# Moving the deferred modulation GEMV steps (`mods`) out of the SSM block loop and into the conv/FNet section

A Trainium2 kernel in Tile, reviewed for correctness before it was run.

## The reference

~~~python
import jax, jax.numpy as jnp
from jax import lax
import numpy as np
D_MODEL = 1024
BATCH = 1
SEQ = 1024
DEPTH = 1
GRID_W = 64
CTX_LEN = 256
D_MIX = D_MODEL
N_GROUPS = 4
D_GROUP = D_MIX // N_GROUPS
CONV_WIDTH = 31
FNET_HEADS = 4
FNET_HEAD_DIM = D_GROUP // FNET_HEADS
NA_HEADS = 4
NA_HEAD_DIM = D_GROUP // NA_HEADS
NA_WIN_ROWS = 8
NA_WIN_COLS = 16
NA_QBLOCK_COLS = 16
NA_KBLOCK_COLS = NA_QBLOCK_COLS + NA_WIN_COLS
SSM_GROUP_CH = 16
SSM_GROUPS = D_GROUP // SSM_GROUP_CH
SSM_STATE = 64
D_FF = 4 * D_MODEL
EPS = 1e-6
COLS_CONV = 2 * D_GROUP
COLS_FNET = D_GROUP
COLS_NA = 3 * D_GROUP
COLS_SSM = D_GROUP
IN_COLS = COLS_CONV + COLS_FNET + COLS_NA + COLS_SSM
kernel_name = "hybrid_parallel_group_dit_block"
def rmsnorm(x, g):
    xf = x.astype(jnp.float32)
    y = xf * lax.rsqrt(jnp.mean(xf * xf, axis=-1, keepdims=True) + EPS)
    return (y * g.astype(jnp.float32)).astype(x.dtype)
def layernorm(x, g, b):
    xf = x.astype(jnp.float32)
    mu = jnp.mean(xf, axis=-1, keepdims=True)
    var = jnp.mean(jnp.square(xf - mu), axis=-1, keepdims=True)
    y = (xf - mu) * lax.rsqrt(var + EPS)
    return (y * g.astype(jnp.float32) + b.astype(jnp.float32)).astype(x.dtype)
def modulate(h, shift, scale):
    return h * (1 + scale) + shift
def group_rmsnorm(y, g):
    shp = y.shape
    yf = y.astype(jnp.float32).reshape(shp[:-1] + (N_GROUPS, D_GROUP))
    yf = yf * lax.rsqrt(jnp.mean(yf * yf, axis=-1, keepdims=True) + EPS)
    return (yf.reshape(shp) * g.astype(jnp.float32)).astype(y.dtype)
def split_cols(p):
    o1 = COLS_CONV
    o2 = o1 + COLS_FNET
    o3 = o2 + COLS_NA
    return p[..., :o1], p[..., o1:o2], p[..., o2:o3], p[..., o3:]
def conformer_conv(u, w_dw, b_dw, ln_g, ln_b, w_pw, b_pw):
    a, g = jnp.split(u, 2, axis=-1)
    v = a * jax.nn.sigmoid(g)
    v = lax.conv_general_dilated(
        v, w_dw[:, None, :], window_strides=(1,),
        padding=[(CONV_WIDTH // 2, CONV_WIDTH // 2)],
        dimension_numbers=("NWC", "WIO", "NWC"),
        feature_group_count=D_GROUP) + b_dw
    v = jax.nn.silu(layernorm(v, ln_g, ln_b))
    return v @ w_pw + b_pw
def fourier_mix(u, w_f, b_f):
    bsz, L, _ = u.shape
    uh = u.astype(jnp.float32).reshape(bsz, L, FNET_HEADS, FNET_HEAD_DIM)
    f = jnp.fft.fftn(uh, axes=(1, 3), norm="ortho").real
    return f.reshape(bsz, L, D_GROUP).astype(u.dtype) @ w_f + b_f
def neighbourhood_attention(q, k, v, kc, vc, rpb):
    bsz, L = q.shape[0], q.shape[1]
    rows = L // GRID_W
    wr = min(NA_WIN_ROWS, rows)
    ncb = GRID_W // NA_QBLOCK_COLS
    scale = NA_HEAD_DIM ** -0.5
    grid = lambda t: t.reshape(bsz, rows, GRID_W, NA_HEADS, NA_HEAD_DIM)
    qg, kg, vg = grid(q), grid(k), grid(v)
    r = jnp.arange(rows)
    row_start = jnp.clip(r - wr // 2, 0, rows - wr)
    row_idx = row_start[:, None] + jnp.arange(wr)
    j = jnp.arange(ncb)
    kcol_start = jnp.clip(j * NA_QBLOCK_COLS - NA_WIN_COLS // 2, 0, GRID_W - NA_KBLOCK_COLS)
    col_idx = kcol_start[:, None] + jnp.arange(NA_KBLOCK_COLS)
    row_sel = row_idx[:, None, :, None]
    col_sel = col_idx[None, :, None, :]
    kb = kg[:, row_sel, col_sel]
    vb = vg[:, row_sel, col_sel]
    qb = qg.reshape(bsz, rows, ncb, NA_QBLOCK_COLS, NA_HEADS, NA_HEAD_DIM)
    qcol = j[:, None] * NA_QBLOCK_COLS + jnp.arange(NA_QBLOCK_COLS)
    cstart = jnp.clip(qcol - NA_WIN_COLS // 2, 0, GRID_W - NA_WIN_COLS)
    kcol = col_idx[:, None, :]
    in_win = (kcol >= cstart[:, :, None]) & (kcol < cstart[:, :, None] + NA_WIN_COLS)
    dr = row_idx - r[:, None] + (NA_WIN_ROWS - 1)
    dc = jnp.clip(kcol - qcol[:, :, None] + (NA_WIN_COLS - 1), 0, 2 * NA_WIN_COLS - 2)
    bias = rpb[:, dr[:, None, None, :, None], dc[None, :, :, None, :]]
    s_loc = jnp.einsum("brjqhd,brjikhd->bhrjqik", qb, kb,
                       preferred_element_type=jnp.float32) * scale
    s_loc = s_loc + bias[None].astype(jnp.float32)
    s_loc = jnp.where(in_win[:, :, None, :], s_loc, jnp.float32(-1e30))
    s_ctx = jnp.einsum("brjqhd,bchd->bhrjqc", qb, kc,
                       preferred_element_type=jnp.float32) * scale
    n_loc = wr * NA_KBLOCK_COLS
    s = jnp.concatenate([s_loc.reshape(s_loc.shape[:5] + (n_loc,)), s_ctx], axis=-1)
    p = jax.nn.softmax(s, axis=-1).astype(v.dtype)
    p_loc = p[..., :n_loc].reshape(s_loc.shape)
    p_ctx = p[..., n_loc:]
    out = (jnp.einsum("bhrjqik,brjikhd->brjqhd", p_loc, vb)
           + jnp.einsum("bhrjqc,bchd->brjqhd", p_ctx, vc))
    return out.reshape(bsz, L, D_GROUP)
def context_attention(q, k, v):
    s = jnp.einsum("bqhd,bkhd->bhqk", q, k, preferred_element_type=jnp.float32) * NA_HEAD_DIM ** -0.5
    p = jax.nn.softmax(s, axis=-1).astype(v.dtype)
    out = jnp.einsum("bhqk,bkhd->bqhd", p, v)
    return out.reshape(q.shape[0], q.shape[1], D_GROUP)
def _scan_op(e1, e2):
    a1, b1 = e1
    a2, b2 = e2
    return a1 * a2, a2 * b1 + b2
def diag_scan(a_bar, bu, reverse):
    a = jnp.broadcast_to(a_bar, bu.shape)
    _, h = lax.associative_scan(_scan_op, (a, bu), axis=1, reverse=reverse)
    return h
def s5_bidirectional(u_x, u_c, a_re, a_im, log_dt, b_re, b_im, c_re, c_im, d_skip,
                     w_glu, b_glu, with_ctx_out):
    f32 = jnp.float32
    bsz, L, _ = u_x.shape
    n_ctx = u_c.shape[1]
    ux = u_x.astype(f32).reshape(bsz, L, SSM_GROUPS, SSM_GROUP_CH)
    uc = u_c.astype(f32).reshape(bsz, n_ctx, SSM_GROUPS, SSM_GROUP_CH)
    d = d_skip.astype(f32).reshape(SSM_GROUPS, SSM_GROUP_CH)
    uxc = ux.astype(jnp.complex64)
    ucc = uc.astype(jnp.complex64)
    y_x = d * ux
    y_c = d * uc
    for dirn, reverse in ((0, False), (1, True)):
        lam = lax.complex(a_re[dirn].astype(f32), a_im[dirn].astype(f32))
        dt = jnp.exp(log_dt[dirn].astype(f32))[:, None]
        a_bar = jnp.exp(lam * dt)
        b_bar = ((a_bar - 1) / lam)[..., None] * lax.complex(
            b_re[dirn].astype(f32), b_im[dirn].astype(f32))
        c_mat = lax.complex(c_re[dirn].astype(f32), c_im[dirn].astype(f32))
        h_c = diag_scan(a_bar, jnp.einsum("blgm,gpm->blgp", ucc, b_bar), reverse)
        h0 = h_c[:, 0] if reverse else h_c[:, -1]
        bu_x = jnp.einsum("blgm,gpm->blgp", uxc, b_bar)
        edge = -1 if reverse else 0
        bu_x = bu_x.at[:, edge].add(a_bar * h0)
        h_x = diag_scan(a_bar, bu_x, reverse)
        y_x = y_x + jnp.einsum("blgp,gmp->blgm", h_x, c_mat).real
        if with_ctx_out:
            y_c = y_c + jnp.einsum("blgp,gmp->blgm", h_c, c_mat).real
    def glu(y):
        z = y.reshape(y.shape[0], y.shape[1], D_GROUP).astype(u_x.dtype) @ w_glu + b_glu
        a, g = jnp.split(z, 2, axis=-1)
        return a * jax.nn.sigmoid(g)
    return glu(y_x), (glu(y_c) if with_ctx_out else None)
def squared_relu_mlp(h, w1, b1, w2, b2):
    return jnp.square(jax.nn.relu(h @ w1 + b1)) @ w2 + b2
def setup_inputs(seed: int = 0) -> dict:
    key = jax.random.key(seed)
    ks = iter(jax.random.split(key, 48))
    nrm = lambda shape, s: s * jax.random.normal(next(ks), shape, jnp.float32)
    Ld = DEPTH
    G, P, M = SSM_GROUPS, SSM_STATE, SSM_GROUP_CH
    n = jnp.arange(P, dtype=jnp.float32)
    return {
        "x": nrm((BATCH, SEQ, D_MODEL), 1.0),
        "c": nrm((BATCH, D_MODEL), 1.0),
        "ctx": nrm((BATCH, CTX_LEN, D_MODEL), 1.0),
        "c_ctx": nrm((D_MODEL,), 1.0),
        "w_mod": nrm((Ld, D_MODEL, 6 * D_MODEL), D_MODEL ** -0.5),
        "b_mod": nrm((Ld, 6 * D_MODEL), 0.02),
        "g_norm_mix": 1.0 + nrm((Ld, D_MODEL), 0.02),
        "w_in": nrm((Ld, D_MODEL, IN_COLS), D_MODEL ** -0.5),
        "conv_w_dw": nrm((Ld, CONV_WIDTH, D_GROUP), CONV_WIDTH ** -0.5),
        "conv_b_dw": nrm((Ld, D_GROUP), 0.02),
        "conv_ln_g": 1.0 + nrm((Ld, D_GROUP), 0.02),
        "conv_ln_b": nrm((Ld, D_GROUP), 0.02),
        "conv_w_pw": nrm((Ld, D_GROUP, D_GROUP), D_GROUP ** -0.5),
        "conv_b_pw": nrm((Ld, D_GROUP), 0.02),
        "fnet_w": nrm((Ld, D_GROUP, D_GROUP), D_GROUP ** -0.5),
        "fnet_b": nrm((Ld, D_GROUP), 0.02),
        "na_rpb": nrm((Ld, NA_HEADS, 2 * NA_WIN_ROWS - 1, 2 * NA_WIN_COLS - 1), 0.1),
        "ssm_a_re": -0.5 + nrm((Ld, 2, G, P), 0.01),
        "ssm_a_im": jnp.pi * n + nrm((Ld, 2, G, P), 0.01),
        "ssm_log_dt": jax.random.uniform(next(ks), (Ld, 2, G), jnp.float32,
                                         minval=float(np.log(1e-3)), maxval=float(np.log(1e-1))),
        "ssm_b_re": nrm((Ld, 2, G, P, M), (2 * M) ** -0.5),
        "ssm_b_im": nrm((Ld, 2, G, P, M), (2 * M) ** -0.5),
        "ssm_c_re": nrm((Ld, 2, G, M, P), P ** -0.5),
        "ssm_c_im": nrm((Ld, 2, G, M, P), P ** -0.5),
        "ssm_d": nrm((Ld, D_GROUP), 0.5),
        "ssm_w_glu": nrm((Ld, D_GROUP, 2 * D_GROUP), D_GROUP ** -0.5),
        "ssm_b_glu": nrm((Ld, 2 * D_GROUP), 0.02),
        "g_group": 1.0 + nrm((Ld, D_MIX), 0.02),
        "w_out": nrm((Ld, D_MIX, D_MODEL), D_MIX ** -0.5),
        "b_out": nrm((Ld, D_MODEL), 0.02),
        "g_norm_mlp": 1.0 + nrm((Ld, D_MODEL), 0.02),
        "w_ff1": nrm((Ld, D_MODEL, D_FF), D_MODEL ** -0.5),
        "b_ff1": nrm((Ld, D_FF), 0.02),
        "w_ff2": nrm((Ld, D_FF, D_MODEL), D_FF ** -0.5),
        "b_ff2": nrm((Ld, D_MODEL), 0.02),
        "g_final": 1.0 + nrm((D_MODEL,), 0.02),
    }
def reference(x, c, ctx, c_ctx, w_mod, b_mod, g_norm_mix, w_in,
              conv_w_dw, conv_b_dw, conv_ln_g, conv_ln_b, conv_w_pw, conv_b_pw,
              fnet_w, fnet_b, na_rpb,
              ssm_a_re, ssm_a_im, ssm_log_dt, ssm_b_re, ssm_b_im, ssm_c_re, ssm_c_im,
              ssm_d, ssm_w_glu, ssm_b_glu,
              g_group, w_out, b_out, g_norm_mlp, w_ff1, b_ff1, w_ff2, b_ff2, g_final):
    bsz, L, _ = x.shape
    n_ctx = ctx.shape[1]
    for l in range(DEPTH):
        ctx_out = l < DEPTH - 1
        mod_x = jax.nn.silu(c) @ w_mod[l] + b_mod[l]
        mod_c = jax.nn.silu(c_ctx) @ w_mod[l] + b_mod[l]
        sh1, sc1, gt1, sh2, sc2, gt2 = jnp.split(mod_x[:, None, :], 6, axis=-1)
        ch1, cc1, cg1, ch2, cc2, cg2 = jnp.split(mod_c, 6)
        px = modulate(rmsnorm(x, g_norm_mix[l]), sh1, sc1) @ w_in[l]
        pc = modulate(rmsnorm(ctx, g_norm_mix[l]), ch1, cc1) @ w_in[l]
        conv_x, fnet_x, qkv_x, ssm_x = split_cols(px)
        conv_c, fnet_c, qkv_c, ssm_c = split_cols(pc)
        qkv_x = qkv_x.reshape(bsz, L, 3, NA_HEADS, NA_HEAD_DIM)
        qkv_c = qkv_c.reshape(bsz, n_ctx, 3, NA_HEADS, NA_HEAD_DIM)
        y_conv_x = conformer_conv(conv_x, conv_w_dw[l], conv_b_dw[l], conv_ln_g[l],
                                  conv_ln_b[l], conv_w_pw[l], conv_b_pw[l])
        y_fnet_x = fourier_mix(fnet_x, fnet_w[l], fnet_b[l])
        y_na_x = neighbourhood_attention(qkv_x[:, :, 0], qkv_x[:, :, 1], qkv_x[:, :, 2],
                                         qkv_c[:, :, 1], qkv_c[:, :, 2], na_rpb[l])
        y_ssm_x, y_ssm_c = s5_bidirectional(
            ssm_x, ssm_c, ssm_a_re[l], ssm_a_im[l], ssm_log_dt[l], ssm_b_re[l], ssm_b_im[l],
            ssm_c_re[l], ssm_c_im[l], ssm_d[l], ssm_w_glu[l], ssm_b_glu[l], ctx_out)
        mix_x = jnp.concatenate([y_conv_x, y_fnet_x, y_na_x, y_ssm_x], axis=-1)
        out_x = group_rmsnorm(mix_x, g_group[l]) @ w_out[l] + b_out[l]
        x_mid = x + gt1 * out_x
        if ctx_out:
            y_conv_c = conformer_conv(conv_c, conv_w_dw[l], conv_b_dw[l], conv_ln_g[l],
                                      conv_ln_b[l], conv_w_pw[l], conv_b_pw[l])
            y_fnet_c = fourier_mix(fnet_c, fnet_w[l], fnet_b[l])
            y_na_c = context_attention(qkv_c[:, :, 0], qkv_c[:, :, 1], qkv_c[:, :, 2])
            mix_c = jnp.concatenate([y_conv_c, y_fnet_c, y_na_c, y_ssm_c], axis=-1)
            out_c = group_rmsnorm(mix_c, g_group[l]) @ w_out[l] + b_out[l]
            ctx_mid = ctx + cg1 * out_c
        hx = modulate(rmsnorm(x_mid, g_norm_mlp[l]), sh2, sc2)
        x = x_mid + gt2 * squared_relu_mlp(hx, w_ff1[l], b_ff1[l], w_ff2[l], b_ff2[l])
        if ctx_out:
            hc = modulate(rmsnorm(ctx_mid, g_norm_mlp[l]), ch2, cc2)
            ctx = ctx_mid + cg2 * squared_relu_mlp(hc, w_ff1[l], b_ff1[l], w_ff2[l], b_ff2[l])
    return rmsnorm(x, g_final)
_first_inputs = setup_inputs
def setup_inputs(seed=0):
    import zlib
    import numpy as np
    out = dict(_first_inputs(seed))
    spreads = {}
    factors = {'g_norm_mix': 5.588,
     'conv_b_dw': 7.34,
     'conv_ln_g': 8.0,
     'conv_ln_b': 8.0,
     'conv_b_pw': 6.857,
     'fnet_b': 8.0,
     'na_rpb': 8.0,
     'ssm_a_re': 8.0,
     'ssm_b_glu': 7.287,
     'g_group': 6.015,
     'b_out': 5.418,
     'g_norm_mlp': 3.408,
     'b_ff1': 4.191,
     'b_ff2': 8.0,
     'g_final': 2.992}
    for name, (base, spread) in spreads.items():
        noise = np.random.default_rng([zlib.crc32(name.encode()), seed]).standard_normal(out[name].shape)
        drawn = base * np.exp(spread * noise) if base else spread * noise
        out[name] = __import__('jax').numpy.asarray(drawn.astype(out[name].dtype))
    for name, factor in factors.items():
        out[name] = (out[name] * factor).astype(out[name].dtype)
    return out
_narrow_inputs = setup_inputs
def setup_inputs(seed=0):
    out = dict(_narrow_inputs(seed))
    wider = {'conv_b_dw': 3.24,
     'conv_ln_g': 5.72,
     'conv_ln_b': 5.85,
     'conv_b_pw': 5.14,
     'fnet_b': 3.44,
     'ssm_a_re': 12.0,
     'g_group': 3.22,
     'b_out': 3.3,
     'b_ff2': 9.01,
     'g_final': 3.34}
    for name, times in wider.items():
        mean = out[name].mean()
        out[name] = (mean + times * (out[name] - mean)).astype(out[name].dtype)
    return out
_drawn_inputs = setup_inputs
def setup_inputs(seed=0):
    import zlib
    import numpy as np
    out = dict(_drawn_inputs(seed))
    spreads = {}
    factors = {}
    for name, (base, spread) in spreads.items():
        noise = np.random.default_rng([zlib.crc32(name.encode()), seed]).standard_normal(out[name].shape)
        drawn = base * np.exp(spread * noise) if base else spread * noise
        out[name] = __import__('jax').numpy.asarray(drawn.astype(out[name].dtype))
    for name, factor in factors.items():
        out[name] = (out[name] * factor).astype(out[name].dtype)
    return out
~~~

## The kernel before

This version passed the check below.

Parts that the change does not touch are left out, as marked.

~~~python
from contextlib import ExitStack
import numpy as np
import concourse.bass as bass
import concourse.tile as tile
from concourse import mybir
F32 = mybir.dt.float32
F32R = mybir.dt.float32r
I32 = mybir.dt.int32
AF = mybir.ActivationFunctionType
ALU = mybir.AluOpType
AX = mybir.AxisListType
PSUM = bass.MemoryType.PSUM
DRAM = bass.MemoryType.DRAM
P = 128
T = 1024
H = 512
TC = 256
EPS = 1e-6
MAGIC = 12582912.0
TWO_PI = 6.2831845
PI_ = 3.14159225
NQ = 159
COLS = {}
# ... lines 24 to 30 left out
NCOLS = _n
CST = {}
# ... lines 33 to 37 left out
NCST = _n
def ap(t, off, pat):
    return bass.AP(tensor=t.tensor, offset=t.offset + off, ap=[list(p) for p in pat])
def body(tc, A, out, dbg=None):
    nc = tc.nc
    V, S, G, PE, SP = nc.vector, nc.scalar, nc.gpsimd, nc.tensor, nc.sync
# ... lines 44 to 46 left out
    NG, NS, NM, NF, NA = False, False, True, False, True
    es = ExitStack()
    def open_pool(name, side=None, space=None, stack=None):
# ... lines 50 to 56 left out
        return (stack or es).enter_context(tc.tile_pool(**kw))
# ... lines 58 to 75 left out
    def ps_tile(tag, name, n=512):
        return cur["pool"].tile([P, n], F32, name=name, tag=tag, bufs=cur["tags"][tag])
# ... lines 78 to 84 left out
    cols = clow.tile([P, NCOLS - 40], F32, name="cols")
    SP.dma_start(cols, A["cols"][:, 0:NCOLS - 40])
    colf = const.tile([P, 40], F32, name="colf")
    ident = const.tile([P, P], F32, name="ident")
    cst = clow.tile([P, NCST - P], F32, name="cst")
# ... lines 90 to 98 left out
    inv256 = clow.tile([P, P], F32, name="inv256")
    V.memset(inv256, 1.0 / 256)
    invc = const.tile([P, 2], F32, name="invc")
    V.memset(invc[:, 0:1], 1.0 / 1024)
    V.memset(invc[:, 1:2], 1.0 / 256)
    epsc = const.tile([P, 1], F32, name="epsc")
    V.memset(epsc, EPS)
    mod = clow.tile([P, 6, 8, 2], F32, name="mod")
    gsc = clow.tile([P, 8, 2], F32, name="gsc")
    gsc2 = clow.tile([P, 8], F32, name="gsc2")
    gb2 = clow.tile([P, 8], F32, name="gb2")
    sT = clow.tile([P, 8, 32], F32, name="sT")
    V.memset(sT, 0.0)
    cc = C("cc", 0, 16)
    cth = clow.tile([P, 16], F32, name="cth")
# ... lines 114 to 116 left out
    def gemv(pool, wm, n, place, pt=None):
# ... lines 118 to 122 left out
        rows = pool.tile([P, n], F32, name="gv_rows", tag="gv_rows", bufs=2)
# ... lines 124 to 131 left out
    def rsqrt(pool, src, n, scale=1.0):
        rt = lambda name, dt=F32: pool.tile([P, 4], dt, name=name, tag=name, bufs=2)[:, :n]
# ... lines 134 to 145 left out
    def rstd_col(pool, pt, acc, n, wi, newton=True):
# ... lines 147 to 150 left out
        if not newton:
            sd = pool.tile([P, 4], F32, name="sd", tag="sd", bufs=2)
            S.activation(sd[:, :nb], pa[:, :nb], AF.Sqrt, bias=epsc)
            rc = pool.tile([P, 4], F32, name="rc", tag="rc", bufs=2)
# ... lines 155 to 164 left out
    def sumsq(pool, xs, n, eng=V):
        acc = pool.tile([P, n], F32, name="acc", tag="sqa", bufs=2)
        for k in range(8):
            if k == 0:
                S.activation(acc, xs[k], AF.Square)
            else:
                sq = pool.tile([P, n], F32, name="sq", tag="nt", bufs=3)
# ... lines 172 to 174 left out
    def normchunk(pool, x, n, g, sh, pb, name, tag, hpool):
        t = pool.tile([P, n], F32, name="nt", tag="nt", bufs=3)
        V.scalar_tensor_tensor(t, x, g, pb[:, :n], ALU.mult, ALU.mult)
        nb = 32 if tag == "h" else 16
        hi = hpool.tile([P, n], F32R, name=name + "h", tag=tag, bufs=nb)
        S.activation(hi, t, AF.Identity, bias=sh)
        lo = hpool.tile([P, n], F32R, name=name + "l", tag=tag, bufs=nb)
# ... lines 182 to 187 left out
    def load_w(src, lo_eng=None, name="w"):
        raw = wts.tile([P, 8, P], F32, name="wraw", tag="wraw", bufs=3)
        SP.dma_start(raw, src)
        hi = wts.tile([P, 8, P], F32R, name="whi", tag="whi", bufs=3)
        S.activation(hi, raw, AF.Copy)
        lo = wts.tile([P, 8, P], F32R, name="wlo", tag="wlo", bufs=3)
# ... lines 194 to 204 left out
    def group_norm_d(pool, g, src, dst):
        sq = [pool.tile([P, H], F32, name="gsq", tag="gsq", bufs=2) for _ in range(2)]
# ... lines 207 to 213 left out
    q_d = dram.tile([256, T], F32, name="q_d")
    KW = T + 2 * TC
    k_d = dram.tile([256, KW], F32, name="k_d")
    v_d = dram.tile([T, 256], F32, name="v_d")
    vc_d = dram.tile([TC, 256], F32, name="vc_d")
    u_d = dram.tile([2, P, T], F32, name="u_d")
    us_d = dram.tile([256, 8, 160], F32, name="us_d")
    kb = dram.tile([16, 16, 15, 16], F32, name="kb")
    ys_d = dram.tile([256, 8, P], F32, name="ys_d")
    yg_d = dram.tile([2, 2, P, T], F32, name="yg_d")
# ... lines 224 to 226 left out
    def load_x(hf):
        x = [p1.tile([P, 2, H], F32, name="x", tag="x", bufs=8) for _ in range(4)]
# ... lines 229 to 236 left out
    FIRST = (12, 13, 8)
    cw = {}
    def load_wm(k):
        r = [p1.tile([P, 4, 256], F32, name="wm", tag="wm", bufs=3),
             wts.tile([P, 4, 256], F32, name="wm", tag="wraw", bufs=3)]
# ... lines 242 to 252 left out
    GB = 2
    NB_ = 16 // GB
# ... lines 255 to 257 left out
    PR = {}
    def tn(name, pool=None):
        return (pool or tp).tile([P, 16], F32, name="t_" + name)
    def ssm_loads():
# ... lines 262 to 264 left out
        bn = [sp.tile([P, 2, 160], F32, name="bn", tag="ss", bufs=4).rearrange("p a b -> p (a b)")[:, :256]
              for _ in range(2)]
        cn = sp.tile([P, 2, 256], F32, name="cn")
# ... lines 268 to 271 left out
    def ssm_params():
        E_ = G
        ldt, bn, cn = PR["loads"]
        def expparts(x, pre):
# ... lines 276 to 285 left out
            ni = tp.tile([P, 16], I32, name="t_" + pre + "i")
# ... lines 287 to 316 left out
        pw_r = tp.tile([P, 10, 16], F32, name="pw_r")
        pw_i = tp.tile([P, 10, 16], F32, name="pw_i")
# ... lines 319 to 339 left out
        def cmul(orr, oi, ar_, ai_, br_, bi_, shape, tg, eng, neg_i=False):
            def tmp_():
                if shape is None:
                    return sp.tile([P, 2, 160], F32, name="cm", tag="ss", bufs=4).rearrange(
                        "p a b -> p (a b)")[:, :256].rearrange("p (a b) -> p a b", a=16)
                return tp.tile(shape, F32, name="cm", tag=tg, bufs=2)
# ... lines 346 to 363 left out
        pa_r = sp.tile([P, 10, 16], F32, name="pa_r")
        pa_i = sp.tile([P, 10, 16], F32, name="pa_i")
        pb_r = sp.tile([P, 8, 16], F32, name="pb_r")
        pb_i = sp.tile([P, 8, 16], F32, name="pb_i")
# ... lines 368 to 383 left out
        bb_r = sp.tile([P, 16, 16], F32, name="bb_r")
        bb_i = sp.tile([P, 16, 16], F32, name="bb_i")
        cmul(bb_r, bb_i, bc16(zr), bc16(zi), b3(bn[0]), b3(bn[1]), None, "ss", G)
        tst.close()
        bm = sp.tile([P, 2, 16, 32], F32, name="bm")
# ... lines 389 to 394 left out
    def tms(name, w):
        return sp.tile([P, GB, w], F32, name=name, tag="ss", bufs=4)
    cxs = []
    def new_cx(pool):
        cxs.append(pool.tile([P, 2, GB, 272], F32, name=f"cx{len(cxs)}"))
        G.memset(cxs[-1], 0.0)
    def ssm_setup(b):
# ... lines 402 to 414 left out
        ca = sp.tile([P, 2, GB, 160], F32, name="ca", tag="ca", bufs=1)
# ... lines 416 to 433 left out
        kt_ = sp.tile([32 * GB, 240], F32, name="kt_", tag="kt_", bufs=2)
# ... lines 435 to 437 left out
        tz = sp.tile([P, GB, P], F32, name="tz", tag="tz", bufs=3)
# ... lines 439 to 442 left out
        wt = sp.tile([P, GB, 2, P], F32, name="wt", tag="wt", bufs=3)
# ... lines 444 to 480 left out
    MODS = 16
    def mods(n):
        for _ in range(n):
            i, rows = mod_state
            if i < MODS:
                wm = wts.tile([P, 8, P], F32, name="wmB", tag="wraw", bufs=3)
# ... lines 487 to 501 left out
            if i < MODS:
                mod_state[0], mod_state[1] = i + 1, gv.tile([P, P], F32, name="gv_rows", tag="gv_rows", bufs=2)
# ... lines 504 to 516 left out
    def e2_tile(name):
        return xp.tile([P, H], F32, name=name, tag="e2", bufs=4)
    def ev_ssm(m, hf, o):
        t = e2_tile("pS").rearrange("p (j c) -> p j c", j=8)
        S.copy(t[:, ::-1, :], o.rearrange("p (c j) -> p j c", j=8))
        S.dma_start(us_d[m * P:(m + 1) * P, :, 32 + hf * 64:96 + hf * 64], t)
    def ev_k(ti, hf, o):
        t = e2_tile("kt")
        S.copy(t, o)
        S.dma_start(k_d[(ti - 8) * P:(ti - 7) * P, TC + hf * H:TC + (hf + 1) * H], t)
    def ev_q(ti, hf, o):
        t = qt_[ti][:, hf * H:(hf + 1) * H]
        S.copy(t.rearrange("p (j r c) -> p j r c", j=4, c=16), o.rearrange("p (r j c) -> p j r c", j=4, c=16))
        S.dma_start(q_d[(ti - 6) * P:(ti - 5) * P, hf * H:(hf + 1) * H], t)
    def ev_u(ti, hf, o):
        t = e2_tile("ut")
        S.copy(t, o)
        S.dma_start(u_d[ti - 4, :, hf * H:(hf + 1) * H], t)
    SP.dma_start(colf, A["cols"][:, NCOLS - 40:])
    ctt = []
    for k in range(8):
        ctt.append(xp.tile([P, TC], F32, name="ctt", tag="hc", bufs=16))
        SP.dma_start(ctt[k], A["ctxT"][:, k, :])
    for hf in range(2):
        for ti in FIRST:
            o = x_tile(cw[ti], hf, (("mm", "gn"), ("at", "gv"))[hf][ti == 8])
            if ti >= 12:
                ev_ssm(ti - 12, hf, o)
            else:
                ev_k(ti, hf, o)
    gvp = ps_tile("gv", "gvp")
    ch, cl = modnorm(xp, sumsq(xp, ctt, TC), ctt, TC,
                     lambda k: gsc[:, k, 1:2], lambda k: mod[:, 0, k, 1:2], "c", "hc", xp, pt=st_tile)
    def c_tile(w):
        o = mm_tile()
        mm3(o[:, :TC], [(w[0][:, k, :], w[1][:, k, :], ch[k], cl[k]) for k in range(8)])
        return o
    for m in range(2):
        o = c_tile(cw[12 + m])
        pC = xp.tile([P, 8, 32], F32, name="pC", tag="pC", bufs=1)
        S.copy(pC[:, ::-1, :], o[:, :TC].rearrange("p (c j) -> p j c", j=8))
        S.dma_start(us_d[m * P:(m + 1) * P, :, 0:32], pC)
    def k_ctx(ti):
        o = c_tile(cw[ti])
        kc = xp.tile([P, TC], F32, name="kc", tag="pC", bufs=1)
        S.copy(kc, o[:, :TC])
        for c0 in (0, TC + T):
            S.dma_start(k_d[(ti - 8) * P:(ti - 7) * P, c0:c0 + TC], kc)
    k_ctx(8)
    sp2 = open_pool("ssm2", "right", stack=sset)
    def tmp(name, w, tag):
        return sp2.tile([P, GB, w], F32, name=name, tag=tag, bufs=2)
    def ssm_tables(b):
        g0 = GB * b
        ph, p2 = [sp2.tile([P, GB, NQ], F32, name=n, tag=n, bufs=1) for n in ("ph", "p2")]
        for g in range(GB):
            S.activation(ph[:, g, :], K("nidx"), AF.Copy, scale=th_h[:, g0 + g:g0 + g + 1])
        V.tensor_scalar(fl(p2), fl(ph), MAGIC, MAGIC, ALU.add, ALU.subtract)
        V.tensor_tensor(fl(ph), fl(p2), fl(ph), ALU.subtract)
        for g in range(GB):
            V.scalar_tensor_tensor(ph[:, g, :], K("nidx"), th_l[:, g0 + g:g0 + g + 1], ph[:, g, :],
                                   ALU.mult, ALU.subtract)
        V.tensor_scalar(fl(p2), fl(ph), MAGIC, MAGIC, ALU.add, ALU.subtract)
        V.tensor_tensor(fl(ph), fl(p2), fl(ph), ALU.subtract)
        snt = sp2.tile([P, GB, NQ], F32, name="snt", tag="sn", bufs=2)
        cst_ = sp2.tile([P, GB, NQ], F32, name="cst_", tag="cs_", bufs=2)
        S.activation(fl(snt), fl(ph), AF.Sin, scale=-TWO_PI)
        S.activation(fl(p2), fl(ph), AF.Sin, scale=PI_)
        S.activation(fl(cst_), fl(p2), AF.Square)
        V.tensor_scalar(fl(cst_), fl(cst_), -2.0, 1.0, ALU.mult, ALU.add)
        return snt, cst_
    def ssm_main(b, cx_, tz, wt, snt, cst_):
        g0 = GB * b
        U = sp2.tile([P, GB, 192], F32, name="U", tag="U", bufs=2)
        for g in range(GB):
            SP.dma_start(U[:, g, 0:160], ap(us_d, (GB * b + g) * 16 * 1280, [[160, 8], [1280, 16], [1, 160]]))
        G.tensor_copy(U[:, :, 160:192], U[:, :, 0:32])
        Ss = sp2.tile([P, 2, GB, NQ], F32, name="Ss", tag="Ss", bufs=2)
        for g in range(GB):
            ps = at_tile("ps")
            for i in range(2):
                for d in range(2):
                    PE.matmul(ps[64 * d:64 * d + 64, i * NQ:(i + 1) * NQ], wt[:, g, i, 64 * d:64 * d + 64],
                              U[:, g, 191:191 - NQ:-1] if d else U[:, g, 0:NQ], start=True, stop=True,
                              skip_group_check=True)
            S.copy(Ss[:, :, g, :], ps[:, :2 * NQ].rearrange("p (i q) -> p i q", i=2))
        s_r, s_i = fl(Ss[:, 0]), fl(Ss[:, 1])
        r1, r2, r3, r4 = [tmp(f"ro{i}", NQ, t) for i, t in enumerate(("ra", "rc", "rb", "rc"))]
        V.tensor_tensor(fl(r1), s_r, fl(cst_), ALU.mult)
        G.tensor_tensor(fl(r2), s_i, fl(snt), ALU.mult)
        V.tensor_tensor(fl(r3), s_i, fl(cst_), ALU.mult)
        G.tensor_tensor(fl(r4), s_r, fl(snt), ALU.mult)
        V.tensor_tensor(fl(r1), fl(r1), fl(r2), ALU.add)
        V.tensor_tensor(fl(r3), fl(r3), fl(r4), ALU.subtract)
        for i, src in ((0, r1), (1, r3)):
            for g in range(GB):
                r_ = rho[:, g0 + g:g0 + g + 1].to_broadcast([P, NQ])
                V.tensor_tensor_scan(Ss[:, i, g, :], r_, src[:, g, :], 0.0, ALU.mult, ALU.add)
        xs = slice(31, 159)
        h1, h2_, h3, h4 = [tmp(f"hr{i}", P, t) for i, t in enumerate(("ra", "rc", "rb", "rc"))]
        V.tensor_tensor(h1, Ss[:, 0, :, xs], cst_[:, :, xs], ALU.mult)
        G.tensor_tensor(h2_, Ss[:, 1, :, xs], snt[:, :, xs], ALU.mult)
        V.tensor_tensor(h3, Ss[:, 1, :, xs], cst_[:, :, xs], ALU.mult)
        G.tensor_tensor(h4, Ss[:, 0, :, xs], snt[:, :, xs], ALU.mult)
        V.tensor_tensor(h1, h1, h2_, ALU.subtract)
        V.tensor_tensor(h3, h3, h4, ALU.add)
        py = at_tile("py")
        for g in range(GB):
            o = py[:, g * P:(g + 1) * P]
            PE.matmul(o, tz[:, g, :], U[:, g, 32:160], start=True, stop=False)
            for i, h in enumerate((h1, h3)):
                PE.matmul(o, cx_[:, i, g, 144:272], h[:, g, :], start=False, stop=False)
                PE.matmul(o, cx_[:, i, g, 0:128], h[:, g, ::-1], start=False, stop=i == 1)
        yt = tmp("yt", P, "yt")
        S.copy(fl(yt), py[:, :GB * P])
        for g in range(GB):
            S.dma_start(ap(ys_d, (GB * b + g) * 16 * 1024, [[128, 8], [1024, 16], [1, 128]]), yt[:, g, :])
    rho, th_h, th_l = PR["rho"], PR["th_h"], PR["th_l"]
    new_cx(sp2)
    ready[0] += ssm_tables(0)
    for b in range(NB_):
        if b + 1 < NB_:
            ready.append(ssm_setup(b + 1) + ssm_tables(b + 1))
        ssm_main(b, *ready[b])
        mods(1)
    tap("ys", ys_d)
    sset.close()
    mods(1)
    cw[9] = load_w(A["w_in"][9])
    for hf in range(2):
        ev_k(9, hf, x_tile(cw[9], hf))
    k_ctx(9)
    mods(0)
    for ti in (4, 5):
        w = load_w(A["w_in"][ti])
        for hf in range(2):
            ev_u(ti, hf, x_tile(w, hf))
            mods(2)
    wv = []
    for q in range(2):
        wv.append(load_w(A["w_v"][q]))
    wv = [[t.rearrange("p a b -> p (a b)").rearrange("p (k c) -> p k c", c=256) for t in w] for w in wv]
    for tb in range(10):
        o = mm_tile()
        pairs = []
        for k in range(8):
            if tb < 8:
                hf, b = divmod(tb, 4)
                a_, b_ = hh[hf][k][:, b * P:(b + 1) * P], hl[hf][k][:, b * P:(b + 1) * P]
            else:
                b = tb - 8
                a_, b_ = ch[k][:, b * P:(b + 1) * P], cl[k][:, b * P:(b + 1) * P]
            pairs.append((a_, b_, wv[k // 4][0][:, k % 4, :], wv[k // 4][1][:, k % 4, :]))
        mm3(o[:, :256], pairs)
        vt = xp.tile([P, 256], F32, name="vt", tag="vt", bufs=1)
        S.copy(vt, o[:, :256])
        if tb < 8:
            S.dma_start(v_d[tb * P:(tb + 1) * P, :], vt)
        else:
            S.dma_start(vc_d[(tb - 8) * P:(tb - 7) * P, :], vt)
    tap("v", v_d)
    cts.close()
    cs = ExitStack()
    cp = open_pool("conv", "left", stack=cs)
    vs = []
    for m in range(2):
        v = cp.tile([P, T + 30], F32, name=f"cv{m}")
        V.memset(v[:, 0:15], 0.0)
        V.memset(v[:, T + 15:T + 30], 0.0)
        vs.append(v)
    wdw = cp.tile([P, 62], F32, name="wdw")
    V.tensor_scalar(wdw, C("w_dw", 0, 62), 0.5, None, ALU.mult)
    def conv_in(m):
        w = load_w(A["w_in"][2 + m])
        gth = [cp.tile([P, H], F32, name="cth", tag="csq", bufs=2) for _ in range(2)]
        for hf in range(2):
            S.activation(gth[hf], x_tile(w, hf), AF.Tanh, scale=0.5)
        w = load_w(A["w_in"][m])
        for hf in range(2):
            V.scalar_tensor_tensor(vs[m][:, 15 + hf * H:15 + (hf + 1) * H], gth[hf], 1.0, x_tile(w, hf),
                                   ALU.add, ALU.mult)
    sh = open_pool("shared", "left", stack=cs)
    ka = open_pool("keys", "left", stack=cs)
    gl = ExitStack()
    gp = open_pool("glu", "left", stack=gl)
    q4 = lambda name, dt=F32: sh.tile([P, T], dt, name=name, tag="q4", bufs=9)
    norms = []
    conv_in(0)
    h2 = lambda t: t.rearrange("p (m c) -> p m c", m=2)
    gr = h2(q4("gr"))
    SP.dma_start(gr, A["w_glu"])
    gh, glo = h2(q4("gh", F32R)), h2(q4("glo", F32R))
    split(gh, glo, gr)
    bg = gp.tile([P, 4], F32, name="bg")
    V.tensor_scalar(bg, C("b_glu", 0, 4), 0.5, None, ALU.mult)
    yv = ap(ys_d, 0, [[T, P], [P * T, 2], [1, T]])
    for hf in range(2):
        sl = slice(hf * H, (hf + 1) * H)
        ysb = h2(q4("ysb"))
        SP.dma_start(ysb, yv[:, :, sl])
        yh, yl = h2(q4("yh", F32R)), h2(q4("yl", F32R))
        split(yh, yl, ysb, V)
        ths = []
        for m in range(2):
            og, oa = st_tile("og"), at_tile("oa")
            for o, c in ((og, 2 + m), (oa, m)):
                cs_ = slice(c * P, (c + 1) * P)
                mm3(o, [(gh[:, k, cs_], glo[:, k, cs_], yh[:, k], yl[:, k]) for k in range(2)])
            th = gp.tile([P, H], F32, name="gth", tag="gth", bufs=4)
            S.activation(th, og, AF.Tanh, scale=0.5, bias=bg[:, 2 + m:3 + m])
            a1 = gp.tile([P, H], F32, name="ga", tag="gsq", bufs=2)
            S.activation(a1, oa, AF.Identity, scale=0.5, bias=bg[:, m:m + 1])
            V.scalar_tensor_tensor(th, th, 1.0, a1, ALU.add, ALU.mult)
            ths.append(th)
            if "y_sm" in dbg:
                for i in range(4):
                    SP.dma_start(dbg["y_sm"][m, :, 4 * hf + i:T:8], th[:, i * P:(i + 1) * P])
        norms.append((3, ths, [yg_d[1, m, :, sl] for m in range(2)]))
    for a_ in norms[-2:]:
        group_norm_d(gp, *a_)
    fwr = gp.tile([P, 2, 256], F32, name="fwr", tag="gsq", bufs=2)
    SP.dma_start(fwr, A["w_fnet"])
    fwh = gp.tile([P, 2, 256], F32R, name="fwh")
    fwl = gp.tile([P, 2, 256], F32R, name="fwl")
    split(fwh, fwl, fwr)
    zz = q4("zz")
    altr, z5 = zz[0:1, 0:257], zz[0:1, 512:768]
    SP.dma_start(altr, A["alt"])
    ut = [q4("fu") for _ in range(2)]
    for m in range(2):
        SP.dma_start(ut[m], u_d[m])
    dft = []
    for i in range(2):
        dft.append(q4("dft").rearrange("p (a b) -> p a b", a=4))
        SP.dma_start(dft[i], A["dft"][:, 4 * i:4 * i + 4, :])
    ue, uo = [], []
    for m in range(2):
        t = q4("eo")
        ue.append(t[:, 0:H])
        uo.append(t[:, H:T])
        V.tensor_copy(ue[m][:, 0:1], ut[m][:, 0:1])
        V.memset(uo[m][:, 0:1], 0.0)
        V.tensor_tensor(ue[m][:, 1:H], ut[m][:, 1:H], ut[m][:, T - 1:H:-1], ALU.add)
        G.tensor_tensor(uo[m][:, 1:H], ut[m][:, 1:H], ut[m][:, T - 1:H:-1], ALU.subtract)
    pz5 = st_tile("pz5")
    for m in range(2):
        PE.matmul(pz5[0:1, m * P:(m + 1) * P], ut[m][:, H:H + 1], K("bdc"), start=True, stop=True)
    S.copy(z5, pz5[0:1, :256])
    Z = []
    for par in range(2):
        z = q4("Z").rearrange("p (q t c) -> p q t c", q=2, t=2)
        for q in range(2):
            pz = (at_tile, st_tile)[q]("pz")
            ts_ = slice(256 * q + par, 256 * q + 256, 2)
            for m in range(2):
                for i, (u, t) in enumerate(((ue, K("bdc")), (uo, K("bds")))):
                    PE.matmul(pz[:, i * 256 + m * P:i * 256 + (m + 1) * P], u[m][:, ts_], t, start=True, stop=True)
            S.copy(z[:, q].rearrange("p a b -> p (a b)"), pz)
        Z.append(z)
    fh, fl_, ws = [], [], []
    for m in range(2):
        ms = slice(m * P, (m + 1) * P)
        pp, pq = at_tile("pp"), st_tile("pq")
        for par in range(2):
            o = pp[:, 256 * par:256 * par + 256]
            for q in range(2):
                PE.matmul(o, Z[par][:, q, 0, ms], dft[0][:, 2 * par + q, :], start=q == 0, stop=par == 1 and q == 1,
                          skip_group_check=True)
            if par == 0:
                PE.matmul(o, z5[:, ms], altr[:, 0:256], start=False, stop=True, skip_group_check=True)
        for par in range(2):
            o = pq[:, 256 * par:256 * par + 255 + par]
            for q in range(2):
                PE.matmul(o, Z[par][:, q, 1, ms], dft[1][:, 2 * par + q, 0:255 + par], start=q == 0, stop=q == 1,
                          skip_group_check=True)
        for q in range(2):
            PE.matmul(pq[:, 255:256], Z[0][:, q, 0, ms], dft[1][:, q, 255:256], start=q == 0, stop=False,
                      skip_group_check=True)
        PE.matmul(pq[:, 255:256], z5[:, ms], altr[:, 256:257], start=False, stop=True, skip_group_check=True)
        ws.append((pp, pq))
    for m in range(2):
        pp, pq = ws[m]
        ws[m] = w = q4("ab")
        S.copy(w[:, 0:H], pp)
        S.copy(w[:, H:T], pq)
    for m in range(2):
        w = ws[m]
        a_, b_ = gp.tile([P, H], F32, name="fa", tag="gsq", bufs=2), gp.tile([P, H], F32, name="fb", tag="gsq", bufs=2)
        V.tensor_tensor(a_[:, 0:256], w[:, 0:256], w[:, 256:512], ALU.add)
        V.tensor_tensor(a_[:, 256:512], w[:, 0:256], w[:, 256:512], ALU.subtract)
        G.tensor_tensor(b_[:, 0:256], w[:, 512:768], w[:, 768:1024], ALU.add)
        V.tensor_tensor(b_[:, 256:512], w[:, 512:768], w[:, 768:1024], ALU.subtract)
        f = q4("ff")
        V.tensor_copy(f[:, 0:1], a_[:, 0:1])
        V.tensor_tensor(f[:, 1:256], a_[:, 1:256], b_[:, 0:255], ALU.subtract)
        V.tensor_copy(f[:, 256:257], b_[:, 511:512])
        V.tensor_tensor(f[:, 511:256:-1], a_[:, 257:512], b_[:, 256:511], ALU.add)
        V.tensor_copy(f[:, 512:513], a_[:, 256:257])
        G.tensor_tensor(f[:, 513:768], a_[:, 257:512], b_[:, 256:511], ALU.subtract)
        V.tensor_copy(f[:, 768:769], b_[:, 255:256])
        V.tensor_tensor(f[:, T - 1:768:-1], a_[:, 1:256], b_[:, 0:255], ALU.add)
        if m == 0:
            tap("f0", f)
        fh.append(q4("fh", F32R))
        fl_.append(q4("fl_", F32R))
        split(fh[m], fl_[m], f)
    for hf in range(2):
        sl = slice(hf * H, (hf + 1) * H)
        yf = q4("yf").rearrange("p (m c) -> p m c", m=2)
        for m in range(2):
            ms = slice(m * P, (m + 1) * P)
            o = (at_tile, st_tile)[m]("fo")
            mm3(o, [(fwh[:, k, ms], fwl[:, k, ms], fh[k][:, sl], fl_[k][:, sl]) for k in range(2)])
            S.activation(yf[:, m, :], o, AF.Identity, bias=C("b_fnet", m))
        if "y_f0" in dbg:
            SP.dma_start(dbg["y_f0"][:, sl], yf[:, 0, :])
        norms.append((1, [yf[:, m, :] for m in range(2)], [yg_d[0, m, :, sl] for m in range(2)]))
    for a_ in norms[-2:]:
        group_norm_d(gp, *a_)
    conv_in(1)
    qt_ = {}
    for ti in (6, 7):
        qt_[ti] = q4("qt")
        w = load_w(A["w_in"][ti])
        for hf in range(2):
            ev_q(ti, hf, x_tile(w, hf))
            mods(1)
    vcx = ka.tile([P, 2, 256], F32, name="vcx")
    SP.dma_start(vcx, ap(vc_d, 0, [[256, P], [P * 256, 2], [1, 256]]))
    bts = []
    for jc in range(3):
        bts.append(ka.tile([P, 1024], F32, name=f"bt{jc}"))
        G.memset(bts[jc][:, 384:640], 0.0)
    JC, C0 = (0, 1, 1, 2), (0, 8, 24, 32)
    NU = 32
    heads, windows, state = {}, {}, {}
    unit = lambda n: (n // 16, n // 4 % 4, n % 4)
    def prep_bias(q):
        if q < 8:
            rh, hd = q // 4, q % 4
            windows[q] = ka.tile([P, 12, 48], F32, name="wt_", tag="wt_", bufs=2)
            SP.dma_start(windows[q], A["rpb"][hd, :, 4 - 4 * rh:16 - 4 * rh, :])
    def prep_head(q):
        rh, hd = q // 4, q % 4
        kr, kh, kl, qq = q4("kr"), q4("kh", F32R), q4("kl", F32R), q4("qq", F32R)
        qs, qr = qq[:, :H], qq[:, H:].bitcast(F32)
        for h in range(2):
            SP.dma_start(kr[64 * h:64 * h + 64], ap(k_d, hd * 64 * KW + H * rh, [[KW, 64], [1, T]]))
        for h in range(2):
            SP.dma_start(qr[64 * h:64 * h + 64], ap(q_d, hd * 64 * T + H * rh, [[T, 64], [1, H]]))
        split(kh, kl, kr, V)
        S.activation(qs, qr, AF.Copy, scale=-0.125)
        V.scalar_tensor_tensor(qs[64:128], qr[64:128], -0.125, qs[64:128].bitcast(F32), ALU.mult, ALU.subtract)
        heads[q] = kh, kl, qs
    def prep_values(p, j):
        rh, pr = divmod(p, 2)
        vw = ka.tile([P, 3, P], F32, name="vw", tag="vw", bufs=4)
        for i in range(3):
            SP.dma_start(vw[:, i, :], ap(v_d, ((rh + i) * 256 + C0[j]) * 256 + pr * P, [[64 * 256, 4], [256, 32], [1, P]]))
        state["vw", p, j] = vw
    def bias(n):
        rh, hd, j = unit(n)
        jc, side = JC[j], hd % 2
        t = bts[jc][:, 640 * side:640 * side + 384].rearrange("p (r c) -> p r c", c=32)
        b0 = (16, 8, 0)[jc]
        G.tensor_tensor(t, K("colm")[:, None, jc * 32:(jc + 1) * 32].to_broadcast([P, 12, 32]),
                        windows[n // 4][:, :, b0:b0 + 32], ALU.subtract)
        G.tensor_tensor(t, t, K("rowm")[:, rh * 12:rh * 12 + 12, None].to_broadcast([P, 12, 32]), ALU.add)
    prep_bias(0)
    prep_head(0)
    for j in range(4):
        prep_values(0, j)
    prep_bias(1)
    for jc in (0, 1, 3):
        bias(jc)
    prep_bias(2)
    for jc in (0, 1, 3):
        bias(4 + jc)
    NP_TAPS = 7
    accs = [None, None]
    def tap_steps(m, hf):
        if hf == 0:
            accs[m] = cp.tile([P, T], F32, name="cacc", tag="c4", bufs=2)
        o_ = hf * H
        acc = accs[m][:, o_:o_ + H]
        w = lambda k: wdw[:, m * 31 + k:m * 31 + k + 1]
        x = lambda k: vs[m][:, o_ + k:o_ + k + H]
        pacc = cp.tile([P, H], F32, name="pacc", tag="csq", bufs=2)
        S.activation(pacc, x(0), AF.Copy, scale=w(0))
        V.tensor_scalar(acc, x(NP_TAPS), w(NP_TAPS), C("b_dw", m), ALU.mult, ALU.add)
        done = 1
        for n, k in enumerate(range(NP_TAPS + 1, 31)):
            if done < NP_TAPS and done * (30 - NP_TAPS) <= n * NP_TAPS:
                t = cp.tile([P, H], F32, name="ptmp", tag="csq", bufs=2)
                S.activation(t, x(done), AF.Copy, scale=w(done))
                G.tensor_tensor(pacc, pacc, t, ALU.add)
                done += 1
            V.scalar_tensor_tensor(acc, x(k), w(k), acc, ALU.mult, ALU.add)
            yield
        assert done == NP_TAPS
        V.tensor_tensor(acc, acc, pacc, ALU.add)
        yield
    mods(1)
    for _ in tap_steps(0, 0):
        pass
    tap01 = tap_steps(0, 1)
    LATE, LD, H1 = 2, 1, 0
    for _ in range(31 - NP_TAPS - LATE):
        next(tap01)
    hps.close()
    resp = [open_pool("res0", "right")]
    gt_p = open_pool("groups", "right")
    asx = ExitStack()
    gl.close()
    psum_phase(S=2, T=1, mm=1, ch=1)
    mp = open_pool("mix", "left", stack=cs)
    csq = lambda name, dt=F32: mp.tile([P, H], dt, name=name, tag="lsq", bufs=5)
    X = [[None] * 8, [None] * 8]
    pairs_ = [[], []]
    gt1 = lambda k: mod[:, 2, k, 0:1]
    gb1 = clow.tile([P, 8], F32, name="gb1")
    V.tensor_tensor(gb1, mod[:, 2, :, 0], C("b_out", 0, 8), ALU.mult)
    def bias_res(hf, ks):
        for k in ks:
            V.tensor_scalar(X[hf][k], X[hf][k], gb1[:, k:k + 1], None, ALU.add)
    def load_res(hf):
        for q in range(4):
            x = resp[hf].tile([P, 2, H], F32, name="X", tag="X", bufs=4)
            pairs_[hf].append(x)
            SP.dma_start(x, A["xT"][:, 2 * q:2 * q + 2, hf * H:(hf + 1) * H])
            for i in range(2):
                k = 2 * q + i
                X[hf][k] = x[:, i, :]
        if hf == 1:
            bias_res(1, range(8))
    gt_ = {}
    def g_tiles(g, hf, m):
        gt_[g, hf, m] = [gt_p.tile([P, H], F32R, name=n_, tag="g", bufs=16) for n_ in ("gh", "gl")]
        return gt_[g, hf, m]
    def g_load(g, hf, ms=(0, 1)):
        for m in ms:
            hi, lo = g_tiles(g, hf, m)
            raw = csq("graw")
# ... lines 960 to 985 left out
    ORDER = (6, 7, 2, 3, 0, 1, 4, 5)
# ... lines 987 to 1005 left out
    lnc = mp.tile([P, 4], F32, name="lnc")
    pwh = mp.tile([P, 2, 256], F32R, name="pwh")
    pwl = mp.tile([P, 2, 256], F32R, name="pwl")
# ... lines 1009 to 1067 left out
    yna = [apool.tile([P, 4, 256], F32, name=f"yna{rh}") for rh in range(2)]
    ssq = apool.tile([P, 2, 4], F32, name="ssq")
    pT = ps_tile("T", "p_t", 1024)
    def na_steps(rh):
        y = yna[rh]
        for j in range(4):
            t = apool.tile([P, 640], F32, name="nsq", tag="ptt", bufs=2)
# ... lines 1075 to 1080 left out
        for m in range(2):
# ... lines 1082 to 1087 left out
            t = apool.tile([P, 640], F32, name="ntk", tag="ptt", bufs=2)[:, :H]
# ... lines 1089 to 1091 left out
    def scores(n):
# ... lines 1093 to 1095 left out
        if j == 0:
            state["st", n // 4] = apool.tile([P, 12], F32, name="st_", tag="st_", bufs=3)
# ... lines 1098 to 1110 left out
        pr_ = apool.tile([P, 640], F32, name="pr_", tag="pr_", bufs=2)
# ... lines 1112 to 1121 left out
    def transposes(n):
# ... lines 1123 to 1125 left out
        ptt = apool.tile([P, 640], F32, name="ptt", tag="ptt", bufs=2)
# ... lines 1127 to 1152 left out
    def mod_steps():
        for i in range(mod_state[0], 32, 2):
            wm = []
            for q in range(2):
                wm.append(wts.tile([P, 8, P], F32, name="wmB", tag="wraw", bufs=3))
# ... lines 1158 to 1166 left out
            for q in range(2):
                rows.append(gv.tile([P, P], F32, name="gv_rows", tag="gv_rows", bufs=2))
# ... lines 1169 to 1177 left out
    GL = {19: (3, 1, (0,)), 21: (3, 1, (1,)), 23: (1, 1, (0,)), 25: (1, 1, (1,))}
# ... lines 1179 to 1182 left out
    TAPS = 9
# ... lines 1184 to 1187 left out
    FILL, START = 6, 4
# ... lines 1189 to 1191 left out
    LG = (-1, 2, 1, 2, 6, 2, 3, 4)
# ... lines 1193 to 1252 left out
    gt2c = const.tile([P, 8], F32, name="gt2c")
# ... lines 1254 to 1272 left out
    MN = 3
# ... lines 1274 to 1291 left out
    AHEAD = 5
    ES, EP = V, G
    MAN = {mybir.EngineType.PE, mybir.EngineType.Activation, mybir.EngineType.Pool, mybir.EngineType.DVE}
    ON_V = ((0, 1, 3, 4, 6, 7), (2, 5))
    SEGS = ((1, 0, 512), (0, 0, 256), (0, 256, 256))
    def w_split(a):
        n = a.shape[1]
        hi, lo = [wf.tile([P, 2, P], F32R, name=s, tag=s, bufs=6)[:, :n] for s in ("w2h", "w2l")]
# ... lines 1300 to 1302 left out
    def w1_load(f, i):
        r = wf.tile([P, 4, P], F32, name="w1r", tag="w1r", bufs=4)
        SP.dma_start(r, A["w_ff1"][f, :, 4 * i:4 * i + 4])
        return r
    def w2_load(u, p):
        t = wf.tile([P, 5, P], F32, name="w2r", tag="w2r", bufs=2)
# ... lines 1309 to 1313 left out
    def f_tile():
        return fin.tile([P, H], F32, name="ft", tag="ft", bufs=4)
# ... lines 1316 to 1318 left out
    def h_split(t, extra=False):
        if extra:
            hi, lo = [th_p.tile([P, H], F32R, name=s, tag=s, bufs=3) for s in ("th", "tl")]
        else:
            hi, lo = [fin.tile([P, H], F32R, name=s, tag=s, bufs=4) for s in ("fh", "fl")]
# ... lines 1324 to 1329 left out
    B = lambda hf, k0: [(nh[hf][k], nl[hf][k]) for k in range(k0, k0 + 4)]
# ... lines 1331 to 1400 left out
    def q_pieces(u):
# ... lines 1402 to 1411 left out
        def prep(name, h):
            def fn():
                a11, a12, a21, a22 = raws[u]
                if h == 0 and name == "s1":
                    st["ws"] = wf.tile([P, 4, P], F32, name="ws", tag="ws", bufs=1)
# ... lines 1417 to 1534 left out
    with tc.manual_schedule(engines={mybir.EngineType.PE}):
# ... lines 1536 to 1549 left out
        t1_t = lambda: th_p.tile([P, H], F32R, name="c1", tag="c1", bufs=8)
        cb_t = lambda: comb.tile([P, H], F32R, name="cb", tag="cb", bufs=16)
        g_t = lambda: gt_p.tile([P, H], F32R, name="c4", tag="g", bufs=16)
# ... lines 1553 to 1556 left out
        c3 = combine(G, lambda k: wf.tile([P, 4, P], F32, name="ws", tag="ws", bufs=1).rearrange("p a b -> p (a b)"), ((b22, ALU.subtract, b12),), cb_t)
# ... lines 1558 to 1575 left out
    def final(hf, c0, n, acc):
        pb = rstd_bc(last, acc, n, 0, at_tile, NF)
        rb = last.tile([P, H], F32, name="rb", tag="rb", bufs=2)[:, :n]
# ... lines 1579 to 1596 left out
    for hf, c0, n in SEGS:
        acc = last.tile([P, H], F32, name="acc", tag="sqa", bufs=2)[:, :n]
        for k in range(8):
# ... lines 1600 to 1603 left out
            else:
                sq = last.tile([P, H], F32, name="sq", tag="nt", bufs=3)[:, :n]
# ... lines 1606 to 1619 left out
def prep(inp):
    a = {k: np.asarray(v) for k, v in inp.items()}
    A = {}
# ... lines 1623 to 1659 left out
    A = {k: np.ascontiguousarray(v, dtype=np.float32) for k, v in A.items()}
# ... lines 1661 to 1701 left out
def kernel(**inputs):
    import concourse.bacc as bacc
    from concourse.bass_utils import run_bass_kernel_spmd
    A = prep(inputs)
    nc = bacc.Bacc("TRN2", target_bir_lowering=False, num_devices=1)
    aps = {k: nc.dram_tensor("in_" + k, v.shape, F32, kind="ExternalInput").ap() for k, v in A.items()}
    out = nc.dram_tensor("out_0", (P, 8, T), F32, kind="ExternalOutput").ap()
# ... lines 1709 to 1714 left out
~~~

## The change

The adaLN modulation columns not needed at the start are computed in small steps by `mods(n)`, slotted between larger pieces of work. The change takes the step out of each of the eight SSM block iterations, so that weight loads, matmuls and evacuations no longer compete with the scan pipeline. Two steps are put back later, after `conv_in(0)` and before `conv_in(1)`. The aim is to shorten the SSM section while the first 16 modulation chunks still finish before the attention phase, where `mod_steps` takes up the rest.

~~~diff
--- before.py
+++ after.py
@@ -637,9 +637,8 @@
     for b in range(NB_):
         if b + 1 < NB_:
             ready.append(ssm_setup(b + 1) + ssm_tables(b + 1))
         ssm_main(b, *ready[b])
-        mods(1)
     tap("ys", ys_d)
     sset.close()
     mods(1)
     cw[9] = load_w(A["w_in"][9])
@@ -701,8 +700,9 @@
     gp = open_pool("glu", "left", stack=gl)
     q4 = lambda name, dt=F32: sh.tile([P, T], dt, name=name, tag="q4", bufs=9)
     norms = []
     conv_in(0)
+    mods(1)
     h2 = lambda t: t.rearrange("p (m c) -> p m c", m=2)
     gr = h2(q4("gr"))
     SP.dma_start(gr, A["w_glu"])
     gh, glo = h2(q4("gh", F32R)), h2(q4("glo", F32R))
@@ -832,8 +832,9 @@
             SP.dma_start(dbg["y_f0"][:, sl], yf[:, 0, :])
         norms.append((1, [yf[:, m, :] for m in range(2)], [yg_d[0, m, :, sl] for m in range(2)]))
     for a_ in norms[-2:]:
         group_norm_d(gp, *a_)
+    mods(1)
     conv_in(1)
     qt_ = {}
     for ti in (6, 7):
         qt_[ti] = q4("qt")
~~~

## The check

The check is the build for the chip, then a run in the instruction-level simulator with its race detector on. The run must end, and the outputs must be finite and agree with the reference within bounds. The ways it can end:

A. it passes
B. a data race: two accesses to the same memory (SBUF, PSUM or DRAM) that nothing orders, a PSUM bank conflict among them
C. a semaphore race: a wait that different increments can meet, or an increment or clear that is not ordered with a wait and can change what the wait sees
D. deadlock or hang: instructions wait on each other for ever, whether the build finds the cycle, the simulator stops, or the run times out
E. NaN or inf turns up in an output or on the way
F. wrong values: finite, but they differ from the reference by more than the check allows
G. a read of memory that was never written or still holds another tile's data, or an access out of bounds
H. the build refuses the kernel: no space, an operand or instruction that the hardware rules do not allow, or a check of the builder such as low-precision accumulation
I. the chip stops the program with an error

## The review, before the run

Only the number and position of `mods` calls change, so the main question is whether the remaining calls finish the job.

**Call count (least trusted).** `mods` reads `i, rows = mod_state`. If `i < MODS` it loads a weight tile. At its end it sets `mod_state[0], mod_state[1] = i + 1, gv.tile(... "gv_rows" ...)`. The rows made by one call are kept in `mod_state[1]`, so the next call must consume them. Sixteen chunks therefore need 16 producing calls and a 17th to drain, with `MODS = 16`.

Before the change:
- SSM loop, `NB_ = 8`: 8 calls.
- `mods(1)` after `sset.close()`: 1.
- `mods(0)`: 0.
- `mods(2)` over `ti in (4, 5)` and two halves: 8. The running sum is exactly 17, so the drain happens here.
- Four `mods(1)` in the `ti in (6, 7)` loop and one before `tap_steps(0, 0)`: 5 calls with nothing left to do.
- Total: 22.

After the change: 1 + 0 + 8 + 1 (after `conv_in(0)`) + 1 (before `conv_in(1)`) + 4 + 1 = 16. The last call has `i = 15`. It leaves `mod_state = [16, rows of chunk 15]`, and no further call drains it.

**Can something else drain it?** `mod_steps` opens directly with `for i in range(mod_state[0], 32, 2)`. It starts at 16 and appends fresh `gv_rows` tiles to its own `rows`; nothing shown reads `mod_state[1]`. `gvp`, which `mods` presumably uses, is allocated after the FIRST loop, so calls hidden before that point are unlikely. After `psum_phase(S=2, T=1, mm=1, ch=1)` the `gv` tag is gone, so a later hidden `mods` is unlikely too. `conv_in`, `ssm_main` and `tap_steps` are shown and contain none. This remains an inference, since parts of both bodies are left out.

**Consequence.** The 32 deferred chunks fit `mod` indices 2 to 5. In natural order chunk 15 is index 3, k = 7, the last 128 channels of the MLP shift. `mod` is a `clow` tile with no memset shown, allocated early in a pool still in use, so these bytes were never written and read as NaN. The shift enters the second norm as `bias=sh`. A NaN in even one of eight contraction chunks reaches every `h @ w1` output, and then the result.

**Early consumers.** `gb1` reads `mod[:, 2, :, 0]`, chunks 0 to 7. Those are drained by the ninth call, before the conv section. Safe.

**Parity.** `mod_state[0]` is 16, even, so the step of 2 in `mod_steps` covers 16 to 31 without going out of bounds. Safe.

**Slots.** `wraw` has three buffers shared with `load_w`. Calls at the new places alternate with `load_w`. `gv_rows` has two buffers and needs one pending plus one new. The undrained tile has no reader but does not block its slot. No deadlock seen.

**PSUM.** Both new calls come before the phase switch, while `gvp` is live. `at`, `st` and `mm` tiles have separate tags. No new bank sharing.

**Pool lifetime.** `wts` was already used after `cts.close()`, in the `(6, 7)` loop, and `gv` in `mod_steps`. Safe.

**Races and semaphores.** Tile derives the ordering from tile accesses, and the change adds no manual synchronisation. The PE `manual_schedule` block comes much later. Safe.

**SSM loop.** Nothing in `ssm_main`, `ssm_setup` or `ssm_tables` depends on `mods`. Safe.

**E against G.** No earlier tile is seen to own these bytes, so a NaN is likelier than a refused read. If hidden code drains the pending rows, the version passes.

Chances: A 0.16, B 0.02, C 0.01, D 0.03, E 0.65, F 0.04, G 0.07, H 0.02, I 0.00.

Forecast: E.

## The result

The version read memory that it had not written, or went out of bounds.

~~~text
RuntimeError: Attempt to read data for sbuf tensor mod_87 (id: 13) accessed memory that's uninitialized
~~~

## The repair

A later version passed the same check. Against the failing version:

~~~diff
--- before.py
+++ after.py
@@ -530,19 +530,19 @@
         S.dma_start(q_d[(ti - 6) * P:(ti - 5) * P, hf * H:(hf + 1) * H], t)
     def ev_u(ti, hf, o):
         t = e2_tile("ut")
         S.copy(t, o)
         S.dma_start(u_d[ti - 4, :, hf * H:(hf + 1) * H], t)
     SP.dma_start(colf, A["cols"][:, NCOLS - 40:])
     ctt = []
     for k in range(8):
         ctt.append(xp.tile([P, TC], F32, name="ctt", tag="hc", bufs=16))
-        SP.dma_start(ctt[k], A["ctxT"][:, k, :])
+        ctx_in = SP.dma_start(ctt[k], A["ctxT"][:, k, :]).ins
     for hf in range(2):
         for ti in FIRST:
             o = x_tile(cw[ti], hf, (("mm", "gn"), ("at", "gv"))[hf][ti == 8])
             if ti >= 12:
                 ev_ssm(ti - 12, hf, o)
             else:
                 ev_k(ti, hf, o)
     gvp = ps_tile("gv", "gvp")
     ch, cl = modnorm(xp, sumsq(xp, ctt, TC), ctt, TC,
@@ -634,29 +634,29 @@
     rho, th_h, th_l = PR["rho"], PR["th_h"], PR["th_l"]
     new_cx(sp2)
     ready[0] += ssm_tables(0)
     for b in range(NB_):
         if b + 1 < NB_:
             ready.append(ssm_setup(b + 1) + ssm_tables(b + 1))
         ssm_main(b, *ready[b])
     tap("ys", ys_d)
     sset.close()
-    mods(1)
-    cw[9] = load_w(A["w_in"][9])
-    for hf in range(2):
-        ev_k(9, hf, x_tile(cw[9], hf))
-    k_ctx(9)
-    mods(0)
-    for ti in (4, 5):
-        w = load_w(A["w_in"][ti])
+    with tc.issue_after(ctx_in):
+        mods(1)
+        cw[9] = load_w(A["w_in"][9])
         for hf in range(2):
-            ev_u(ti, hf, x_tile(w, hf))
-            mods(2)
+            ev_k(9, hf, x_tile(cw[9], hf))
+        k_ctx(9)
+        for ti in (4, 5):
+            w = load_w(A["w_in"][ti])
+            for hf in range(2):
+                ev_u(ti, hf, x_tile(w, hf))
+                mods(2)
     wv = []
     for q in range(2):
         wv.append(load_w(A["w_v"][q]))
     wv = [[t.rearrange("p a b -> p (a b)").rearrange("p (k c) -> p k c", c=256) for t in w] for w in wv]
     for tb in range(10):
         o = mm_tile()
         pairs = []
         for k in range(8):
             if tb < 8:
@@ -911,19 +911,19 @@
                 t = cp.tile([P, H], F32, name="ptmp", tag="csq", bufs=2)
                 S.activation(t, x(done), AF.Copy, scale=w(done))
                 G.tensor_tensor(pacc, pacc, t, ALU.add)
                 done += 1
             V.scalar_tensor_tensor(acc, x(k), w(k), acc, ALU.mult, ALU.add)
             yield
         assert done == NP_TAPS
         V.tensor_tensor(acc, acc, pacc, ALU.add)
         yield
-    mods(1)
+    mods(2)
     for _ in tap_steps(0, 0):
         pass
     tap01 = tap_steps(0, 1)
     LATE, LD, H1 = 2, 1, 0
     for _ in range(31 - NP_TAPS - LATE):
         next(tap01)
     hps.close()
     resp = [open_pool("res0", "right")]
     gt_p = open_pool("groups", "right")
~~~

## Which parts matter

Each of these was run through the same check:

- only the part of the repair at lines 539 to 539 (from `SP.dma_start(ctt[k], A["ctxT"][:, k, :])`) of the failing version: read memory that it had not written, or went out of bounds, as before
- only the part of the repair at lines 920 to 920 (from `mods(1)`) of the failing version: passed the check

## Why

**The fault.** The edit moves `mods` calls and in doing so changes how many there are. `mods` works with a lag of one call. A call with `i < MODS` takes a weight tile and later sets `mod_state[0], mod_state[1] = i + 1, gv.tile(...)`. The rows it produces are parked in `mod_state[1]`, and a later call must move them into `mod`. With `MODS = 16`, sixteen chunks need sixteen producing calls and one more to place the last rows.

Calls in code order before the edit:
- eight in the SSM loop (`NB_ = 16 // GB = 8`);
- one after `sset.close()`;
- none from `mods(0)`;
- eight from `mods(2)` over `ti in (4, 5)` and two halves;
- four in the `ti in (6, 7)` loop;
- one before `tap_steps(0, 0)`.

That is 22, of which five are spare. The edit removes eight and adds two: 1 + 8 + 1 + 1 + 4 + 1 = 16. The sixteenth call, `mods(1)` before `tap_steps(0, 0)`, handles `i = 15`. It leaves `mod_state[0]` at 16 with one chunk parked.

`mod_steps` starts from `range(mod_state[0], 32, 2)`, that is from 16, and allocates its own rows. Nothing shown picks up the parked chunk. One slice of `mod`, a tile with no memset shown, is never written. A later instruction reads it and the simulator stops: "Attempt to read data for sbuf tensor mod_87 (id: 13) accessed memory that's uninitialized". The read is refused before any NaN can travel further.

**The repair.** `mods(1)` becomes `mods(2)` before `tap_steps(0, 0)`, which brings the total to 17. The seventeenth call finds `i = 16`, so it takes no new weight tile, and the state it passes to `mod_steps` still starts at 16. By the printed lines, what is left for it to do is to finish the parked chunk. Run alone, this one line passed the check. It cures the fault: the missing write now takes place, and it comes before the code that follows in the trace.

**What has nothing to do with it.**
- `ctx_in = SP.dma_start(...).ins` only keeps a handle. Run alone, it failed as before.
- `with tc.issue_after(ctx_in):` adds NoSync ordering edges on that DMA's engine. The calls inside are still 1 + 8, so the count is the same. This part by itself was not run, but the passing run did without it.
- Dropping `mods(0)` changes nothing, since its loop runs zero times.

**What is not settled.** The message names the tensor, not the reading instruction or the slice. Most of the body of `mods` and the initial value of `mod_state` are not printed. A start at 0 and consumption of the rows by the following call are inferred from the printed lines and from the pair of results: 16 calls fail, 17 pass. Which part of `mod` stayed empty depends on the chunk order. In natural order it would be index 3, but no run shows that.

## On a chip

Yes, by the code: no instruction writes that slice of `mod`, so on a chip the reader would take whatever bytes SBUF held there as modulation values, and the output would almost surely be wrong, with nothing shown that would raise an error. This was not run on a chip, and nothing shown says what those bytes would be.

## The review in hindsight

The review found the cause. The deciding step was counting the calls on both sides, 22 against 16, and setting the result against the 17 that a pipeline with a lag of one needs. It then checked that, in the printed lines, `mod_steps` starts at 16 and does not read `mod_state[1]`. The run with `mods(2)` alone confirms that count.

It chose another letter. It wrote that "these bytes were never written and read as NaN", then closed with "No earlier tile is seen to own these bytes, so a NaN is likelier than a refused read" and forecast E at 0.65 against G at 0.07. That took never-written bytes, with no earlier tile owning them, as more likely to get through as NaN than to be refused at the read. The class G is worded to include "a read of memory that was never written", and the review's own finding matched that wording. By its own account the read of `mod` also comes before any NaN could reach an output, so a check on the read would end the run first.

Its placing of the empty slice at index 3, k = 7 rests on natural chunk order, which it stated as a condition, and on each call placing its own rows in `mod`. The message neither confirms nor refutes it.

## What to carry to other kernels

When calls of a step function are moved, add up the calls before and after over every loop trip, and compare the sum with the number of items plus the lag of the software pipeline. A step that parks its result for the next call needs one call more than it has items, and spare calls elsewhere can hide how much margin there is. Check also what the next phase takes over: a start index that has advanced past a parked item does not show that the item was written.
